# Two-block diffusion transformer with latent attention, pooling and Fourier mixing

A Trainium2 kernel in Tile, and a series of changes to it. Each change is traced through the code, then its result is given.

The kernel keeps the residual stream `x` in SBUF and runs two blocks: latent attention with window pooling, then a two-dimensional Fourier mix, each followed by a squared-ReLU MLP. Most matmuls take fp32 operands split into a rounded high part and a low remainder, so that three products rebuild most of the fp32 precision in PSUM. Weights stream over the SP queue into the four-buffer pool `wp` and are split into tiles `H` and `L`, while most modulation rows are reduced on VectorE by `mod_tile` in steps of `mq`. Nearly all activations share the tag `"a"` of pool `ap`, and matmul outputs share six `mm` and two `ms` PSUM banks. The framework's dependency tracking orders writers and readers, and a slot is reused only when every access to its earlier tile is done.

## The inputs

The reference program's inputs, by name, type and shape:

~~~text
x: float32 [1, 256, 2048]
c: float32 [1, 2048]
ctx: float32 [1, 256, 2048]
c_ctx: float32 [2048]
w_mod: float32 [2, 2048, 12288]
b_mod: float32 [2, 12288]
norm1: float32 [2, 2048]
norm2: float32 [2, 2048]
w_in: float32 [1, 2048, 1856]
q_norm: float32 [1, 512]
w_uq: float32 [1, 512, 1536]
kv_norm: float32 [1, 256]
w_ukv: float32 [1, 256, 2048]
w_pool: float32 [1, 4, 256, 256]
pool_scale: float32 [1, 1024]
w_out_even: float32 [1, 2048, 2048]
w_out_odd: float32 [1, 2048, 2048]
w_mlp1: float32 [2, 2048, 8192]
w_mlp2: float32 [2, 8192, 2048]
final_norm: float32 [2048]
~~~

## The kernel

This version passes the check below.

~~~python
import math
from contextlib import ExitStack
import numpy as np
import concourse.bass as bass
import concourse.tile as tile
from concourse import mybir
from concourse._compat import with_exitstack
F32 = mybir.dt.float32
F32R = mybir.dt.float32r
AF = mybir.ActivationFunctionType
ALU = mybir.AluOpType
AX = mybir.AxisListType
P = 128
T = 256
D = 2048
NB = D // P
DFF = 8192
NH = 8
NP = NH // 2
QR = 512
KVR = 256
EPS = 1e-6
SCALE = 192 ** -0.5
WINDOWS = (2, 4, 8, 16)
V_N1 = (0, 16)
V_N2 = (32, 48)
V_FN = 64
V_QN = 80
V_KN = 84
V_PS = 86
V_BM = (94, 190)
V_END = 286
@with_exitstack
def hybrid_dit(ctx: ExitStack, tc: tile.TileContext, xT, ctxT, c2, cb_in, vecs, wmod_s, wmod0, wmod1,
               w_q, w_kv, w_pl, w_uq, w_ukv, w_pool, w_oe, w_oo, w1, w2,
               rope, invc, ident_in, sel_in, dftc, dftn, out):
    nc = tc.nc
    ctx.enter_context(tc.manual_schedule(engines={mybir.EngineType.SP}))
    cp = ctx.enter_context(tc.tile_pool(name="cp", bufs=1))
    wp = ctx.enter_context(tc.tile_pool(name="wp", bufs=4))
    mp = ctx.enter_context(tc.tile_pool(name="mp", bufs=2))
    hp = ctx.enter_context(tc.tile_pool(name="hp", bufs=4))
    ap = ctx.enter_context(tc.tile_pool(name="ap", bufs=44))
    sp = ctx.enter_context(tc.tile_pool(name="sp", bufs=8))
    sq = ctx.enter_context(tc.tile_pool(name="sq", bufs=2))
    tp = ctx.enter_context(tc.tile_pool(name="tp", bufs=4))
    pp = ctx.enter_context(tc.tile_pool(name="pp", bufs=6, space=bass.MemoryType.PSUM))
    pm = ctx.enter_context(tc.tile_pool(name="pm", bufs=2, space=bass.MemoryType.PSUM))
    def unit(name="u"):
        return ap.tile([P, 512], F32R, name=name, tag="a")
    def funit(name="fu"):
        return ap.tile([P, 512], F32, name=name, tag="a")
    def scr(name="s"):
        return sp.tile([P, T], F32, name=name, tag="s")
    def mmb(name="mm"):
        return pp.tile([P, 512], F32, name=name, tag="mm")
    def msb(name="ms"):
        return pm.tile([P, 512], F32, name=name, tag="ms")
    def tiny(n, name="t"):
        return tp.tile([P, 16], F32, name=name, tag=name)[:, :n]
    def mm(o, l, r, start, stop):
        nc.tensor.matmul(o, l, r, start=start, stop=stop, skip_group_check=True)
    def load(src, n=2048):
        w = wp.tile([P, 2048], F32, name="W", tag="W")
        nc.sync.dma_start(w[:, :n], src)
        return w
    def split(w, lo, n):
        h = hp.tile([P, 1024], F32R, name="H", tag="H")
        l = hp.tile([P, 1024], F32R, name="L", tag="L")
        nc.scalar.copy(h[:, :n], w[:, lo:lo + n])
        nc.vector.tensor_tensor(l[:, :n], w[:, lo:lo + n], h.bitcast(F32)[:, :n], ALU.subtract)
        return h, l
    def weights(src, nk, nn):
        w = load(src, nk * nn)
        per = max(1, 1024 // nn)
        got = []
        for k in range(0, nk, per):
            h, l = split(w, k * nn, min(per, nk - k) * nn)
            for i in range(min(per, nk - k)):
                got.append((h[:, i * nn:(i + 1) * nn], l[:, i * nn:(i + 1) * nn]))
        return got
    def split_act(u, src, n=T):
        nc.scalar.copy(u[:, :n], src)
        nc.vector.tensor_tensor(u[:, n:2 * n], src, u.bitcast(F32)[:, :n], ALU.subtract)
    def gather(ps):
        b = scr("b")
        nc.scalar.copy(b, ps[:, T:])
        s = scr("g")
        nc.vector.tensor_tensor(s, ps[:, :T], b, ALU.add)
        return s
    def mod_tile(src, col):
        w = mp.tile([P, 2048], F32, name="M", tag="M")
        nc.sync.dma_start(w, src)
        nc.vector.scalar_tensor_tensor(w, w, 1.0, cb, ALU.mult, ALU.mult, accum_out=col)
    c2s = cp.tile([P, 32], F32, name="c2s")
    nc.sync.dma_start(c2s, c2)
    vec = cp.tile([P, V_END], F32, name="vec")
    nc.sync.dma_start(vec, vecs)
    one = cp.tile([P, P], F32, name="one")
    nc.gpsimd.memset(one, 1.0)
    ones = {}
    for n in (D, QR, KVR):
        ones[n] = cp.tile([P, 1], F32, name=f"ones{n}")
        nc.gpsimd.memset(ones[n], 1.0 / n)
    ident = cp.tile([P, P], F32, name="ident")
    nc.sync.dma_start(ident, ident_in)
    sel = cp.tile([P, 2], F32, name="sel")
    nc.sync.dma_start(sel, sel_in)
    cb = cp.tile([P, D], F32, name="cb")
    x = cp.tile([P, NB, T], F32, name="x")
    mods = [cp.tile([P, 6, NB], F32, name=f"mods{l}") for l in range(2)]
    cmod = cp.tile([P, 2, NB], F32, name="cmod")
    def column(i):
        return vec[:, i:i + 1]
    csil = cp.tile([P, 2, NB], F32, name="csil")
    nc.scalar.activation(csil.rearrange("p a b -> p (a b)"), c2s, AF.Silu)
    nc.sync.dma_start(cb, cb_in)
    nc.scalar.activation(cb, cb, AF.Silu)
    cstf = funit("cstf").rearrange("p (k s) -> p k s", s=32)
    nc.gpsimd.memset(cstf, 0.0)
    nc.vector.tensor_copy(cstf[:, :, 0], csil[:, 0])
    nc.vector.tensor_copy(cstf[:, :, 1], csil[:, 1])
    cst = [ap.tile([P, 4, P], F32R, name=f"cst{i}", tag="a") for i in range(4)]
    for i in range(4):
        nc.gpsimd.memset(cst[i].bitcast(F32), 0.0)
        for s in range(2):
            nc.scalar.copy(cst[i][:, :, s], csil[:, s, 4 * i:4 * i + 4])
            nc.vector.tensor_tensor(cst[i][:, :, 2 + s], csil[:, s, 4 * i:4 * i + 4],
                                    cst[i].bitcast(F32)[:, :, s], ALU.subtract)
    def start_mod(ng, which):
        row = mmb("mrow")
        for kt in range(4):
            w = load(wmod_s[which * 4 + ng, kt])
            wide = kt % 2
            for lo, n in ((0, 1024), (1024, 512 if wide else 1024)):
                h, l = split(w, lo, n)
                for i in range(n // 512):
                    kb = lo // 512 + i
                    mm(row, cst[kt][:, kb, :], h[:, i * 512:(i + 1) * 512], kt == 0 and kb == 0, False)
                    mm(row, cst[kt][:, kb, :], l[:, i * 512:(i + 1) * 512], False, False)
            if wide:
                mm(row[:32], cstf[:, 4 * kt + 3, :], w[:, 1536:], False, kt == 3)
        rs = funit("rows")
        nc.scalar.copy(rs, row)
        tr = msb("mtr")
        for j in range(4):
            mm(tr[:, 2 * j:2 * j + 2], rs[:, j * P:(j + 1) * P], sel, True, True)
        bias = vec[:, V_BM[0] + which * NB + 4 * ng:V_BM[0] + which * NB + 4 * ng + 4]
        trv = tr[:, :8].rearrange("p (j s) -> p j s", s=2)
        nc.vector.tensor_tensor(mods[0][:, which, 4 * ng:4 * ng + 4], trv[:, :, 0], bias, ALU.add)
        nc.vector.tensor_tensor(cmod[:, which, 4 * ng:4 * ng + 4], trv[:, :, 1], bias, ALU.add)
    def sumsq(acc, src, first):
        if first:
            nc.scalar.square(acc, src)
        else:
            q = scr("q")
            nc.scalar.square(q, src)
            nc.vector.tensor_tensor(acc, acc, q, ALU.add)
    def rstd(acc, n, w=T):
        nb = w // P
        ps = msb("var")
        for b in range(nb):
            mm(ps[:, b:b + 1], acc[:, b * P:(b + 1) * P], ones[n][:, :1], True, True)
        v, s, r, a = tiny(4, "va")[:, :nb], tiny(4, "sd")[:, :nb], tiny(4, "rr")[:, :nb], tiny(4, "nw")[:, :nb]
        nc.vector.tensor_scalar(v, ps[:, :nb], EPS, None, ALU.add)
        nc.scalar.activation(s, v, AF.Sqrt)
        nc.vector.reciprocal(r, s)
        nc.vector.tensor_tensor(a, r, r, ALU.mult)
        nc.vector.tensor_tensor(a, a, v, ALU.mult)
        nc.vector.tensor_scalar(a, a, -0.5, 1.5, ALU.mult, ALU.add)
        nc.vector.tensor_tensor(r, r, a, ALU.mult)
        out = msb("rb")
        for b in range(nb):
            d = scr("dg")[:, :P]
            nc.vector.tensor_scalar(d, ident, r[:, b:b + 1], None, ALU.mult)
            mm(out[:, b * P:(b + 1) * P], one, d, True, True)
        return out[:, :w]
    def modulated(src, r, scol, bcol):
        u = unit("h")
        t = scr("xr")
        nc.vector.scalar_tensor_tensor(t, src, scol, r, ALU.mult, ALU.mult)
        nc.scalar.activation(u[:, :T], t, AF.Identity, bias=bcol)
        nc.vector.scalar_tensor_tensor(u[:, T:], t, bcol, u.bitcast(F32)[:, :T], ALU.add, ALU.subtract)
        return u
    def scales(m, which, norm, lo=0, n=NB):
        v = m[:, which, lo:lo + n]
        nc.vector.scalar_tensor_tensor(v, v, 1.0, vec[:, norm + lo:norm + lo + n], ALU.add, ALU.mult)
    qa = [mmb(f"qa{i}") for i in range(2)]
    ka = [mmb(f"ka{i}") for i in range(3)]
    hx, hc = [], []
    cx = []
    def stream_norms():
        for i in range(4):
            nc.sync.dma_start(x[:, 4 * i:4 * i + 4], xT[:, 4 * i:4 * i + 4])
        for i in range(8):
            cx.append(funit("cx").rearrange("p (a b) -> p a b", b=T))
            nc.sync.dma_start(cx[i], ctxT[:, 2 * i:2 * i + 2])
        accx, accc = scr("acx"), scr("acc")
        for i in range(NB):
            sumsq(accx, x[:, i], i == 0)
        for i in range(NB):
            sumsq(accc, cx[i // 2][:, i % 2], i == 0)
        r = funit("rxc")
        nc.scalar.copy(r[:, :T], rstd(accx, D))
        nc.scalar.copy(r[:, T:], rstd(accc, D))
        return r[:, :T], r[:, T:]
    def latents(ng):
        scales(mods[0], 1, V_N1[0], 4 * ng, 4)
        scales(cmod, 1, V_N1[0], 4 * ng, 4)
        wkv = load(w_kv[ng], 1536)
        wq = load(w_q[ng])
        for half in range(2):
            for k in (4 * ng + 2 * half, 4 * ng + 2 * half + 1):
                hc.append(modulated(cx[k // 2][:, k % 2], rc, cmod[:, 1, k:k + 1], cmod[:, 0, k:k + 1]))
                hx.append(modulated(x[:, k], rx, mods[0][:, 1, k:k + 1], mods[0][:, 0, k:k + 1]))
            h, l = split(wkv, 768 * half, 768)
            for i in range(2):
                k = 4 * ng + 2 * half + i
                for j in range(3):
                    js = slice(i * 384 + j * P, i * 384 + (j + 1) * P)
                    for s, u in enumerate((hc[k], hx[k])):
                        o = ka[j][:, s * T:(s + 1) * T]
                        mm(o, h[:, js], u[:, :T], k == 0 and s == 0, False)
                        mm(o, h[:, js], u[:, T:], False, False)
                        mm(o, l[:, js], u[:, :T], False, k == NB - 1 and s == 1)
            h, l = split(wq, 1024 * half, 1024)
            for i in range(2):
                k = 4 * ng + 2 * half + i
                for j in range(4):
                    js = slice(i * 512 + j * P, i * 512 + (j + 1) * P)
                    o = qa[j // 2][:, (j % 2) * T:(j % 2 + 1) * T]
                    mm(o, h[:, js], hx[k][:, :T], k == 0 and j % 2 == 0, False)
                    mm(o, h[:, js], hx[k][:, T:], False, False)
                    mm(o, l[:, js], hx[k][:, :T], False, k == NB - 1 and j % 2 == 1)
    start_mod(0, 1)
    rx, rc = stream_norms()
    start_mod(0, 0)
    for ng in range(4):
        if ng < 3:
            start_mod(ng + 1, 1)
        latents(ng)
        if ng < 3:
            start_mod(ng + 1, 0)
    ropet = funit("ropet").rearrange("p (a b) -> p a b", b=T)
    nc.sync.dma_start(ropet, rope)
    invt = []
    for i in range(2):
        invt += [t for t in [funit("invt")]]
        nc.sync.dma_start(invt[i].rearrange("p (a b) -> p a b", b=T), invc[:, 2 * i:2 * i + 2])
    acck = funit("acck")
    q = funit("kq")
    nc.scalar.square(acck, ka[0])
    nc.scalar.square(q, ka[1])
    nc.vector.tensor_tensor(acck, acck, q, ALU.add)
    rk = funit("rk")
    nc.scalar.copy(rk, rstd(acck, KVR, 512))
    kvh, kvl = [], []
    for j in range(2):
        f = funit("kvf")
        nc.vector.scalar_tensor_tensor(f, ka[j], column(V_KN + j), rk, ALU.mult, ALU.mult)
        kvh.append(unit("kvh"))
        kvl.append(unit("kvl"))
        nc.scalar.copy(kvh[j], f)
        nc.vector.tensor_tensor(kvl[j], f, kvh[j].bitcast(F32), ALU.subtract)
    accq = scr("accq")
    for j in range(4):
        sumsq(accq, qa[j // 2][:, (j % 2) * T:(j % 2 + 1) * T], j == 0)
    rq = scr("rq")
    nc.scalar.copy(rq, rstd(accq, QR))
    ql = []
    for j in range(4):
        f = scr("qf")
        nc.vector.scalar_tensor_tensor(f, qa[j // 2][:, (j % 2) * T:(j % 2 + 1) * T], column(V_QN + j), rq,
                                       ALU.mult, ALU.mult)
        ql.append(unit("ql"))
        split_act(ql[j], f)
    def rotary(s):
        r = scr("rot")
        nc.vector.stream_shuffle(r, s, list(range(16, 32)) + list(range(16)))
        nc.vector.tensor_tensor(s, s, ropet[:, 0, :], ALU.mult)
        nc.vector.tensor_tensor(r, r, ropet[:, 1, :], ALU.mult)
        nc.vector.tensor_tensor(s, s, r, ALU.add)
    krh, krl = unit("krh"), unit("krl")
    kr = scr("kr")
    nc.scalar.copy(kr, ka[2][:, T:])
    rotary(kr)
    nc.scalar.copy(krh[:, :T], ka[2][:, :T])
    nc.vector.tensor_tensor(krl[:, :T], ka[2][:, :T], krh.bitcast(F32)[:, :T], ALU.subtract)
    nc.scalar.copy(krh[:, T:], kr)
    nc.vector.tensor_tensor(krl[:, T:], kr, krh.bitcast(F32)[:, T:], ALU.subtract)
    def product(ps, wts, j, acts, first, last):
        js = slice(j * P, (j + 1) * P)
        n = len(wts)
        for k in range(n):
            h, l = wts[k]
            mm(ps, h[:, js], acts[k], first and k == 0, False)
            mm(ps[:, T:], l[:, js], acts[k][:, :T], False, last and k == n - 1)
    def narrow(o, wts, j, acts, first, last):
        js = slice(j * P, (j + 1) * P)
        n = len(wts)
        for k in range(n):
            h, l = wts[k]
            mm(o, h[:, js], acts[k][:, :T], first and k == 0, False)
            mm(o, h[:, js], acts[k][:, T:], False, False)
            mm(o, l[:, js], acts[k][:, :T], False, last and k == n - 1)
    def linear(src, kts, acts, evac, half=False, extra=None):
        if half:
            bank = [mmb() for _ in range(2)]
            ps = [bank[j // 2][:, (j % 2) * T:(j % 2 + 1) * T] for j in range(4)]
        else:
            ps = [mmb() for _ in range(4)]
        for i, kt in enumerate(kts):
            wts = weights(src(kt), 4, 512)
            if extra:
                extra()
            for k in (0, 2):
                first, last = i == 0 and k == 0, i == len(kts) - 1 and k == 2
                for j in range(4):
                    part = acts[4 * kt + k:4 * kt + k + 2]
                    if half:
                        narrow(ps[j], wts[k:k + 2], j, part, first and j % 2 == 0, last and j % 2 == 1)
                    else:
                        product(ps[j], wts[k:k + 2], j, part, first, last)
                    if last:
                        evac(j, ps[j])
    attn = []
    def project(pr):
        wuq = weights(w_uq[pr], 4, 384)
        wkv = weights(w_ukv[pr], 2, 512)
        qn, kn, vt = [], [], []
        ps = mmb("qn")
        pr_ = mmb("qr")
        narrow(pr_[:, :T], wuq, 2, ql, True, True)
        for j in range(2):
            o = ps[:, j * T:(j + 1) * T]
            narrow(o, wuq, j, ql, j == 0, j == 1)
            qn.append(unit("qn"))
        for j in range(2):
            split_act(qn[j], ps[:, j * T:(j + 1) * T])
        s = scr("qrs")
        nc.scalar.copy(s, pr_[:, :T])
        rotary(s)
        qr = unit("qr")
        split_act(qr, s)
        for j in range(2):
            js = slice(j * P, (j + 1) * P)
            ps = mmb("kn")
            for k in range(2):
                h, l = wkv[k]
                mm(ps, h[:, js], kvh[k], k == 0, False)
                mm(ps, h[:, js], kvl[k], False, False)
                mm(ps, l[:, js], kvh[k], False, k == 1)
            kh, kl = unit("knh"), unit("knl")
            nc.scalar.copy(kh, ps)
            nc.vector.tensor_tensor(kl, ps, kh.bitcast(F32), ALU.subtract)
            kn.append((kh, kl))
        for tb in range(2):
            ps = mmb("v")
            for half in range(2):
                ts = slice((2 * tb + half) * P, (2 * tb + half + 1) * P)
                o = ps[:, half * T:(half + 1) * T]
                for k in range(2):
                    h, l = wkv[k]
                    mm(o, kvh[k][:, ts], h[:, T:], k == 0 and half == 0, False)
                    mm(o, kvl[k][:, ts], h[:, T:], False, False)
                    mm(o, kvh[k][:, ts], l[:, T:], False, k == 1 and half == 1)
            vh, vl = unit("vh"), unit("vl")
            nc.scalar.copy(vh, ps)
            nc.vector.tensor_tensor(vl, ps, vh.bitcast(F32), ALU.subtract)
            vt.append((vh, vl))
        return qn, qr, kn, vt
    def attend(pr, proj):
        qn, qr, kn, vt = proj
        for j in range(2):
            rows = slice(j * 64, (j + 1) * 64)
            kh, kl = kn[j]
            pt = []
            for qb in range(2):
                qh, qlo = slice(qb * P, (qb + 1) * P), slice(T + qb * P, T + (qb + 1) * P)
                ps = mmb("sc")
                mm(ps, qn[j][:, qh], kh, True, False)
                mm(ps, qn[j][:, qh], kl, False, False)
                mm(ps, qn[j][:, qlo], kh, False, False)
                mm(ps, qr[rows, qh], krh[rows], False, False)
                mm(ps, qr[rows, qh], krl[rows], False, False)
                mm(ps, qr[rows, qlo], krh[rows], False, True)
                mx, sm, rs = tiny(1, "mx"), tiny(1, "sm"), tiny(1, "rc")
                nc.vector.reduce_max(mx, ps, axis=AX.X)
                nc.vector.tensor_scalar(mx, mx, -SCALE, None, ALU.mult)
                p = funit("p")
                nc.scalar.activation(p, ps, AF.Exp, bias=mx, scale=SCALE, accum_out=sm)
                nc.vector.reciprocal(rs, sm)
                nc.scalar.mul(p, p, rs)
                pt.append(p)
            po = mmb("pv")
            for kk in range(2):
                tr = msb("tr")
                for half in range(2):
                    for qb in range(2):
                        kb = 2 * kk + half
                        nc.tensor.transpose(tr[:, half * T + qb * P:half * T + (qb + 1) * P],
                                            pt[qb][:, kb * P:(kb + 1) * P], ident)
                for half in range(2):
                    u = unit("pu")
                    split_act(u, tr[:, half * T:(half + 1) * T])
                    vh, vl = vt[kk]
                    vs = slice(half * T + j * P, half * T + (j + 1) * P)
                    mm(po[:, :T], vh[:, vs], u[:, :T], kk == 0 and half == 0, False)
                    mm(po[:, :T], vh[:, vs], u[:, T:], False, False)
                    mm(po[:, :T], vl[:, vs], u[:, :T], False, kk == 1 and half == 1)
            o = unit("at")
            split_act(o, po[:, :T])
            attn.append(o)
    pooled = []
    def pool_in(half):
        def evac(j, ps):
            pad = funit("pad")
            nc.gpsimd.memset(pad[:, :16], 0.0)
            nc.gpsimd.memset(pad[:, 16 + T:32 + T], 0.0)
            nc.scalar.copy(pad[:, 16:16 + T], ps)
            g = 2 * half + j // 2
            cur, lo, hi, d = pad, 0, 32 + T, 1
            while d < WINDOWS[g]:
                nxt = funit("win")
                a, b = (1, 0) if d == 1 else (d // 2, d // 2)
                lo, hi = lo + a, hi - b
                nc.vector.tensor_tensor(nxt[:, lo:hi], cur[:, lo - a:hi - a], cur[:, lo + b:hi + b], ALU.add)
                cur = nxt
                d *= 2
            m = scr("mean")
            nc.vector.tensor_tensor(m, cur[:, 16:16 + T], invt[g // 2][:, (g % 2) * T:(g % 2 + 1) * T], ALU.mult)
            nc.vector.tensor_tensor(m, m, pad[:, 16:16 + T], ALU.subtract)
            u = unit("pl")
            split_act(u, m)
            pooled.append(u)
        linear(lambda kt: w_pl[half, kt], range(4), hx, evac, half=True, extra=lambda: mq.step(R))
    mixed = []
    def pool_out():
        wts = weights(w_pool, 8, 256)
        for g in range(4):
            ps = mmb("po")
            for j in range(2):
                narrow(ps[:, j * T:(j + 1) * T], wts[2 * g:2 * g + 2], j, pooled[2 * g:2 * g + 2], j == 0, j == 1)
            for j in range(2):
                u = unit("mx")
                sc, o = column(V_PS + 2 * g + j), ps[:, j * T:(j + 1) * T]
                nc.scalar.mul(u[:, :T], o, sc)
                nc.vector.scalar_tensor_tensor(u[:, T:], o, sc, u.bitcast(F32)[:, :T], ALU.mult, ALU.subtract)
                mixed.append(u)
    class Mods:
        def __init__(self):
            self.todo = []
            self.due = 0.0
        def add(self, l, which, norm=None):
            src = wmod0[which - 2] if l == 0 else wmod1[which]
            for j in range(NB):
                self.todo.append((l, which, norm, j, src[j]))
        def step(self, n=1.0):
            self.due += n
            while self.due >= 1 and self.todo:
                self.due -= 1
                l, which, norm, j, src = self.todo.pop(0)
                mod_tile(src, mods[l][:, which, j:j + 1])
                if j == NB - 1:
                    v = mods[l][:, which]
                    b = V_BM[l] + which * NB
                    nc.vector.tensor_tensor(v, v, vec[:, b:b + NB], ALU.add)
                    if norm is not None:
                        scales(mods[l], which, norm)
    mq = Mods()
    mq.add(0, 2)
    mq.add(0, 4, V_N2[0])
    mq.add(0, 3)
    R = 1.45
    def residual(l, which, stats, half=False):
        def at(ng):
            def evac(j, ps):
                i = 4 * ng + j
                g = mods[l][:, which, i:i + 1]
                if not half:
                    t = scr("rt")
                    nc.scalar.mul(t, ps[:, T:], g)
                nc.vector.scalar_tensor_tensor(x[:, i], ps[:, :T], g, x[:, i], ALU.mult, ALU.add)
                if not half:
                    nc.vector.tensor_tensor(x[:, i], x[:, i], t, ALU.add)
                if stats is not None:
                    sumsq(stats, x[:, i], i == 0)
            return evac
        return at
    def renorm(acc, l, wsc, wsh):
        r = rstd(acc, D)
        return [modulated(x[:, i], r, mods[l][:, wsc, i:i + 1], mods[l][:, wsh, i:i + 1]) for i in range(NB)]
    def stat(name):
        return sq.tile([P, T], F32, name=name, tag="st")
    def out_pool(ng):
        linear(lambda kt: w_oe[ng, kt], (2, 3), [None] * 8 + mixed, residual(0, 2, None, True)(ng), half=True,
               extra=lambda: mq.step(R))
    pool_in(0)
    pool_in(1)
    pj = project(0)
    mq.step(2 * R)
    pool_out()
    mq.step(R)
    out_pool(0)
    for pr in range(NP):
        attend(pr, pj)
        if pr < NP - 1:
            pj = project(pr + 1)
            mq.step(2 * R)
            out_pool(pr + 1)
    acc = stat("acc0")
    for ng in range(4):
        linear(lambda kt: w_oe[ng, kt], (0, 1), attn, residual(0, 2, acc, True)(ng), half=True,
               extra=lambda: mq.step(R))
    mq.step(99)
    h = renorm(acc, 0, 4, 3)
    def mlp(l, h, acc, every):
        gate = residual(l, 5, acc)
        part = residual(l, 5, None)
        count = [0]
        def extra():
            count[0] += 1
            mq.step(1 if count[0] <= NB else every)
        for ch in range(4):
            hid = []
            def evac(j, ps):
                s = gather(ps)
                r, f = scr("rl"), scr("hd")
                nc.scalar.activation(r, s, AF.Relu)
                nc.scalar.square(f, r)
                u = unit("hid")
                nc.scalar.copy(u[:, :T], f)
                nc.vector.tensor_tensor(u[:, T:], f, u.bitcast(F32)[:, :T], ALU.subtract)
                hid.append(u)
            for ng in range(4):
                linear(lambda kt: w1[l, 4 * ch + ng, kt], range(4), h, evac, extra=extra)
            for ng in range(4):
                linear(lambda kt: w2[l, ch, ng, kt], range(4), hid, (gate if ch == 3 else part)(ng), extra=extra)
    mq.add(0, 5)
    mq.add(1, 1, V_N1[1])
    mq.add(1, 0)
    mq.add(1, 2)
    mq.add(1, 4, V_N2[1])
    mq.add(1, 3)
    acc = stat("acc1")
    mlp(0, h, acc, 0.6)
    wc = load(dftc)
    cw = []
    for i in range(4):
        ch_, cl_ = unit("ch"), unit("cl")
        nc.scalar.copy(ch_, wc[:, i * 512:(i + 1) * 512])
        nc.vector.tensor_tensor(cl_, wc[:, i * 512:(i + 1) * 512], ch_.bitcast(F32), ALU.subtract)
        cw.append((ch_, cl_))
    wn = load(dftn, 1024)
    pos = []
    for i in range(4):
        u = unit("pos")
        split_act(u, wn[:, i * T:(i + 1) * T])
        pos.append(u)
    h = renorm(acc, 1, 1, 0)
    freq = []
    for g in range(4):
        st = []
        for th in range(2):
            hs, ls = slice(th * P, (th + 1) * P), slice(T + th * P, T + (th + 1) * P)
            ps = mmb("f1")
            for k in range(4):
                u = h[4 * g + k]
                wh, wl = cw[k]
                mm(ps, u[:, hs], wh, k == 0, False)
                mm(ps, u[:, hs], wl, False, False)
                mm(ps, u[:, ls], wh, False, k == 3)
            ah = hp.tile([P, 640], F32R, name="ah", tag="H")
            al = hp.tile([P, 640], F32R, name="al", tag="L")
            nc.scalar.copy(ah[:, :512], ps)
            nc.scalar.copy(ah[:, 513:640], ps[:, 1:P])
            nc.scalar.copy(ah[:, 512:513], ps[:, 256:257])
            nc.vector.tensor_tensor(al[:, :512], ps, ah.bitcast(F32)[:, :512], ALU.subtract)
            nc.vector.tensor_copy(al[:, 513:640], al.bitcast(F32)[:, 1:P])
            nc.vector.tensor_copy(al[:, 512:513], al.bitcast(F32)[:, 256:257])
            nc.vector.memset(ah.bitcast(F32)[:, 256:257], 0.0)
            nc.vector.memset(al.bitcast(F32)[:, 256:257], 0.0)
            st.append((ah, al))
        def stage2(o, lo, which, first):
            for th in range(2):
                ah, al = st[th]
                u = pos[2 * which + th]
                ls = slice(lo, lo + P)
                mm(o, ah[:, ls], u[:, :T], first and th == 0, False)
                mm(o, ah[:, ls], u[:, T:], False, False)
                mm(o, al[:, ls], u[:, :T], False, th == 1)
        p0, p1, pmx = mmb("p0"), mmb("p1"), mmb("pmx")
        stage2(p0[:, :T], 0, 0, True)
        stage2(p0[:, T:], 256, 1, False)
        stage2(pmx[:, :T], 512, 0, True)
        stage2(p1[:, :T], 128, 0, True)
        stage2(p1[:, T:], 384, 1, False)
        q0, q1 = scr("q0"), scr("q1")
        nc.scalar.copy(q0, p0[:, T:])
        nc.scalar.copy(q1, p1[:, T:])
        for a, b, op in ((p0, q0, ALU.subtract), (p1, q1, ALU.subtract), (pmx, q0, ALU.add), (p1, q1, ALU.add)):
            f = scr("ff")
            nc.vector.tensor_tensor(f, a[:, :T], b, op)
            u = unit("fr")
            split_act(u, f)
            freq.append(u)
    acc = stat("acc2")
    ev = residual(1, 2, acc)
    for ng in range(4):
        linear(lambda kt: w_oo[ng, kt], range(4), freq, ev(ng), extra=lambda: mq.step(1))
    mq.step(99)
    h = renorm(acc, 1, 4, 3)
    mq.add(1, 5)
    acc = stat("acc3")
    mlp(1, h, acc, 1)
    r = rstd(acc, D)
    for i in range(NB):
        o = scr("o")
        nc.vector.scalar_tensor_tensor(o, x[:, i], column(V_FN + i), r, ALU.mult, ALU.mult)
        nc.sync.dma_start(out[:, i], o)
def _cols(v):
    return v.reshape(-1, P).T
def _pack(w, nn=512, nk=4):
    k, n = w.shape
    t = w.reshape(k // (P * nk), nk, P, n // nn, nn).transpose(3, 0, 2, 1, 4)
    return np.ascontiguousarray(t).reshape(n // nn, k // (P * nk), P, nk * nn)
def _tables():
    n = np.arange(T)
    inv = 10000.0 ** (-2.0 * np.arange(16) / 32)
    inv = inv.astype(np.float32)
    ang = np.concatenate([np.tile((n // 64)[:, None].astype(np.float32) * inv, (1, 2)),
                          np.tile((n % 64)[:, None].astype(np.float32) * inv, (1, 2))], 1)
    sign = np.tile(np.repeat([-1.0, 1.0], 16), 2)
    rope = np.stack([np.tile(np.cos(ang).T, (2, 1)), np.tile((np.sin(ang) * sign).T, (2, 1))], 1)
    cnt = []
    for w in WINDOWS:
        lo, hi = np.clip(n - w // 2, 0, T), np.clip(n + w // 2, 0, T)
        cnt.append(1.0 / (hi - lo))
    invc = np.broadcast_to(np.stack(cnt)[None], (P, 4, T))
    c = np.arange(512)[:, None].astype(np.float64)
    k = np.arange(512)[None]
    dft = np.where(k <= 256, np.cos(2 * np.pi * ((c * k) % 512) / 512),
                   np.sin(2 * np.pi * ((c * (k - 256)) % 512) / 512))
    dftc = dft.reshape(4, P, 512).transpose(1, 0, 2).reshape(P, 2048)
    a = 2 * np.pi * (np.outer(n, n) % T) / T
    s = 1.0 / math.sqrt(T * 512)
    dftn = np.stack([np.cos(a) * s, np.sin(a) * s]).reshape(2, 2, P, T).transpose(2, 0, 1, 3).reshape(P, 1024)
    sel = np.zeros((P, 2))
    sel[:4] = [[1, 0], [0, 1], [1, 0], [0, 1]]
    return [np.ascontiguousarray(t, dtype=np.float32) for t in (rope, invc, np.eye(P), sel, dftc, dftn)]
def _layout(x, c, ctx, c_ctx, w_mod, b_mod, norm1, norm2, w_in, q_norm, w_uq, kv_norm, w_ukv,
            w_pool, pool_scale, w_out_even, w_out_odd, w_mlp1, w_mlp2, final_norm):
    a = {}
    a["xT"] = x[0].T.reshape(NB, P, T).transpose(1, 0, 2)
    a["ctxT"] = ctx[0].T.reshape(NB, P, T).transpose(1, 0, 2)
    a["c2"] = np.concatenate([_cols(c[0]), _cols(c_ctx)], 1)
    a["cb"] = np.broadcast_to(c, (P, D))
    a["vecs"] = np.concatenate([_cols(v) for v in (
        norm1[0], norm1[1], norm2[0], norm2[1], final_norm, q_norm[0], kv_norm[0], pool_scale[0],
        b_mod[0], b_mod[1])], 1)
    a["wmod_s"] = _pack(w_mod[0][:, :2 * D])
    a["wmod0"] = w_mod[0][:, 2 * D:].T.reshape(4, NB, P, D)
    a["wmod1"] = w_mod[1].T.reshape(6, NB, P, D)
    wi = w_in[0]
    a["w_q"] = _pack(wi[:, :512])[0]
    a["w_kv"] = _pack(np.concatenate([wi[:, 512:832], wi[:, 768:832]], 1), 384)[0]
    a["w_pl"] = _pack(wi[:, 832:])
    uq = w_uq[0].reshape(QR, NP, 2, 192)
    uq = np.concatenate([uq[..., :128].reshape(QR, NP, 256), uq[..., 128:].reshape(QR, NP, 128)], 2)
    a["w_uq"] = _pack(uq.reshape(QR, NP * 384), 384)[:, 0]
    ukv = w_ukv[0].reshape(KVR, NP, 2, 2, 128).transpose(0, 1, 3, 2, 4).reshape(KVR, NP * 512)
    a["w_ukv"] = _pack(ukv, 512, 2)[:, 0]
    a["w_pool"] = w_pool[0].reshape(8, P, 256).transpose(1, 0, 2).reshape(P, 2048)
    a["w_oe"] = _pack(w_out_even[0])
    f = np.arange(P)
    perm = np.concatenate([g * 512 + np.concatenate([f, P + f, np.where(f == 0, 256, 512 - f), 384 - f])
                           for g in range(4)])
    a["w_oo"] = _pack(w_out_odd[0][perm])
    a["w1"] = np.stack([_pack(w_mlp1[l]) for l in range(2)])
    a["w2"] = np.stack([np.stack([_pack(w_mlp2[l][i * D:(i + 1) * D]) for i in range(4)]) for l in range(2)])
    for name, t in zip(("rope", "invc", "ident", "sel", "dftc", "dftn"), _tables()):
        a[name] = t
    return {n: np.ascontiguousarray(t) for n, t in a.items()}
def kernel(**inputs):
    import concourse.bacc as _bacc
    from concourse.bass_utils import run_bass_kernel_spmd as _run
    arrays = _layout(**{n: np.asarray(t) for n, t in inputs.items()})
    nc = _bacc.Bacc("TRN2", target_bir_lowering=False, num_devices=1)
    args = [nc.dram_tensor(f"in_{n}", t.shape, mybir.dt.from_np(t.dtype), kind="ExternalInput").ap()
            for n, t in arrays.items()]
    args.append(nc.dram_tensor("out_t", (P, NB, T), F32, kind="ExternalOutput").ap())
    with tile.TileContext(nc) as tc:
        hybrid_dit(tc, *args)
    r = _run(nc, [{f"in_{n}": t for n, t in arrays.items()}], core_ids=[0])
    got = r.results[0]["out_t"].reshape(P, NB, T)
    return np.ascontiguousarray(got.transpose(1, 0, 2).reshape(D, T).T).reshape(1, T, D)
~~~

## The check

Each version is built for the chip and then run in the instruction-level simulator with its race detector on. The run must end, and the outputs must be finite and agree with the reference within bounds. A version can fail by a data race (a PSUM bank conflict among them), a semaphore race, a deadlock, NaN or inf, wrong values, a read of memory that it has not written, or a refusal by the build. The simulator fills memory that was never written with NaN and refuses most reads of bytes that still belong to an earlier tile. Tile gives a tile its slot at its first write; tiles of one tag take their slots in the order in which the code first writes them, while other ready work may be reordered; a deadlock over slots is found when the kernel is built.

## Change 1, to the kernel above

~~~diff
--- before.py
+++ after.py
@@ -40,7 +40,7 @@
     wp = ctx.enter_context(tc.tile_pool(name="wp", bufs=4))
     mp = ctx.enter_context(tc.tile_pool(name="mp", bufs=2))
     hp = ctx.enter_context(tc.tile_pool(name="hp", bufs=4))
-    ap = ctx.enter_context(tc.tile_pool(name="ap", bufs=44))
+    ap = ctx.enter_context(tc.tile_pool(name="ap", bufs=42))
     sp = ctx.enter_context(tc.tile_pool(name="sp", bufs=8))
     sq = ctx.enter_context(tc.tile_pool(name="sq", bufs=2))
     tp = ctx.enter_context(tc.tile_pool(name="tp", bufs=4))
@@ -252,8 +252,7 @@
     nc.scalar.square(acck, ka[0])
     nc.scalar.square(q, ka[1])
     nc.vector.tensor_tensor(acck, acck, q, ALU.add)
-    rk = funit("rk")
-    nc.scalar.copy(rk, rstd(acck, KVR, 512))
+    rk = rstd(acck, KVR, 512)
     kvh, kvl = [], []
     for j in range(2):
         f = funit("kvf")
@@ -265,8 +264,7 @@
     accq = scr("accq")
     for j in range(4):
         sumsq(accq, qa[j // 2][:, (j % 2) * T:(j % 2 + 1) * T], j == 0)
-    rq = scr("rq")
-    nc.scalar.copy(rq, rstd(accq, QR))
+    rq = rstd(accq, QR)
     ql = []
     for j in range(4):
         f = scr("qf")
@@ -413,14 +411,19 @@
             attn.append(o)
     pooled = []
     def pool_in(half):
+        us = []
         def evac(j, ps):
             pad = funit("pad")
             nc.gpsimd.memset(pad[:, :16], 0.0)
             nc.gpsimd.memset(pad[:, 16 + T:32 + T], 0.0)
             nc.scalar.copy(pad[:, 16:16 + T], ps)
+            us.append(pad)
+        linear(lambda kt: w_pl[half, kt], range(4), hx, evac, half=True, extra=lambda: mq.step(R))
+        for j, pad in enumerate(us):
             g = 2 * half + j // 2
+            w = WINDOWS[g]
             cur, lo, hi, d = pad, 0, 32 + T, 1
-            while d < WINDOWS[g]:
+            while d < w:
                 nxt = funit("win")
                 a, b = (1, 0) if d == 1 else (d // 2, d // 2)
                 lo, hi = lo + a, hi - b
@@ -433,7 +436,6 @@
             u = unit("pl")
             split_act(u, m)
             pooled.append(u)
-        linear(lambda kt: w_pl[half, kt], range(4), hx, evac, half=True, extra=lambda: mq.step(R))
     mixed = []
     def pool_out():
         wts = weights(w_pool, 8, 256)
~~~

The change lowers `ap` from 44 to 42 buffers, uses the PSUM results of `rstd` directly as `rk` and `rq` without SBUF copies, and moves the window sums of `pool_in` after its `linear` call. Two things are to be checked: whether 42 slots of tag `"a"` cover the four `pad` tiles held together, and whether each `scalar_tensor_tensor` reading `rk` or `rq` has at most one PSUM tensor input.

When `pool_in(0)` starts, tag `"a"` holds 16 `hx` tiles, `ropet`, two `invt`, two `kvh`, two `kvl`, four `ql`, `krh` and `krl`: 29. Four `pad` tiles make 33, two `win` tiles at a time make 35, and each `pl` follows the last read of its `pad`. In `pool_in(1)`, `invt[0]` is gone and four `pl` are present, so the pads bring the count to 36 at most. The 42 slots cover this.

`rstd` returns `out[:, :w]` of `out = msb("rb")`, a PSUM tile of pool `pm`, and `rk` is now that view. `ka[j]` comes from `mmb`, also PSUM. So `nc.vector.scalar_tensor_tensor(f, ka[j], column(V_KN + j), rk, ALU.mult, ALU.mult)` has two PSUM tensor inputs. The Trainium skill's page "PSUM — Partial Sum Buffer" allows a VectorE instruction one, and states that the chip reads a second as zeros.

The loop that multiplies `qa` by `rq` has the same fault. It stands after the `kvf` loop, so the build stops first at `rk` with j = 0.

Verdict: the build refuses it.

Result: the version was refused by the build.

~~~text
AssertionError: scalar_tensor_tensor: in0 and in1 cannot both be in PSUM; an instruction reads at most one non-scalar input from PSUM (copy one to SBUF first)
  line 695, in kernel: hybrid_dit(tc, *args)
  line 259, in hybrid_dit: nc.vector.scalar_tensor_tensor(f, ka[j], column(V_KN + j), rk, ALU.mult, ALU.mult)
~~~

## Change 2, to the kernel above

This one passes the check and is taken as given; some later changes start from it.

~~~diff
--- before.py
+++ after.py
@@ -40,7 +40,7 @@
     wp = ctx.enter_context(tc.tile_pool(name="wp", bufs=4))
     mp = ctx.enter_context(tc.tile_pool(name="mp", bufs=2))
     hp = ctx.enter_context(tc.tile_pool(name="hp", bufs=4))
-    ap = ctx.enter_context(tc.tile_pool(name="ap", bufs=44))
+    ap = ctx.enter_context(tc.tile_pool(name="ap", bufs=42))
     sp = ctx.enter_context(tc.tile_pool(name="sp", bufs=8))
     sq = ctx.enter_context(tc.tile_pool(name="sq", bufs=2))
     tp = ctx.enter_context(tc.tile_pool(name="tp", bufs=4))
~~~

## Change 3, to the kernel above

~~~diff
--- before.py
+++ after.py
@@ -472,6 +472,22 @@
     mq.add(0, 4, V_N2[0])
     mq.add(0, 3)
     R = 1.45
+    pool_in(0)
+    pj = project(0)
+    mq.step(2 * R)
+    pj2 = project(1)
+    mq.step(2 * R)
+    attend(0, pj)
+    pool_in(1)
+    attend(1, pj2)
+    pj = project(2)
+    mq.step(2 * R)
+    attend(2, pj)
+    pool_out()
+    mq.step(R)
+    pj = project(3)
+    mq.step(2 * R)
+    attend(3, pj)
     def residual(l, which, stats, half=False):
         def at(ng):
             def evac(j, ps):
~~~

The change inserts a sequence of `pool_in`, `project`, `attend` and `pool_out` calls before `residual` and keeps the later calls as they are. Two things are to be checked: whether `out_pool` and the final `linear` calls index the right entries of `mixed` and `attn` after the lists are filled twice, and whether 44 `ap` slots hold `hx`, `pooled`, `pj` and `pj2` together until `attend(0, pj)` releases some.

The inserted calls put eight tiles in `mixed` and eight in `attn`, in head and window order; the retained calls append eight more to each. `out_pool` uses `[None] * 8 + mixed` with kt 2 and 3, indices 8 to 15, which are `mixed[0]` to `mixed[7]`. The final `linear` uses kt 0 and 1, which are `attn[0]` to `attn[7]`. These are the right entries.

Before the insertion tag `"a"` holds 16 `hx`, `ropet`, two `invt`, two `kvh`, two `kvl`, four `ql`, `krh` and `krl`: 29. `pool_in(0)` leaves four `pl`, and the retained `pool_in(0)` keeps `invt[0]` live: 33. `project(0)` adds 11, which makes 44 of 44.

`project(1)` then needs a slot for `qn`. Its PSUM tiles `qn`, two `kn` and two `v` hold five `mm` banks until copied into tiles of `"a"`. The first `sc` of `attend(0, pj)` takes the sixth, and its `Exp` needs `p`, a later tile of `"a"`. The second `sc` finds no bank. Every remaining reader of the 44 tiles needs that bank or a later one, so the circle closes.

Verdict: it deadlocks.

Result: the version deadlocked.

~~~text
DeadlockException: Deadlock detected!
Tile qn_2271 (needed by I-2285, InstTensorCopy from kernel.py::83) is waiting for a slot of tag 'a' of pool 'ap' (bufs=44); all of that tag's slots are held by h_1239, h_1249, h_1327, h_1337, h_1501, h_1511, h_1589, h_1599, h_555, h_565, h_643, h_653, h_897, h_907, h_985, h_995, invt_1674, invt_1676, knh_2171, knh_2182, knl_2172, knl_2183, krh_1780, krl_1781, kvh_1716, kvh_1722, kvl_1717, kvl_1723, pl_2033, pl_2051, pl_2071, pl_2091, ql_1762, ql_1767, ql_1772, ql_1777, qn_2136, qn_2149, qr_2161, ropet_1672, vh_2199, vh_2216, vl_2200, vl_2217.
Tile sc_2380 (needed by I-2381, InstMatmult from kernel.py::62) is waiting for a slot of tag 'mm' of pool 'pp' (bufs=6); all of that tag's slots are held by kn_2299, kn_2310, qn_2245, sc_2364, v_2321, v_2338.
[cut]
~~~

## Change 4, on top of change 2

~~~diff
--- before.py
+++ after.py
@@ -40,7 +40,7 @@
     wp = ctx.enter_context(tc.tile_pool(name="wp", bufs=4))
     mp = ctx.enter_context(tc.tile_pool(name="mp", bufs=2))
     hp = ctx.enter_context(tc.tile_pool(name="hp", bufs=4))
-    ap = ctx.enter_context(tc.tile_pool(name="ap", bufs=42))
+    ap = ctx.enter_context(tc.tile_pool(name="ap", bufs=45))
     sp = ctx.enter_context(tc.tile_pool(name="sp", bufs=8))
     sq = ctx.enter_context(tc.tile_pool(name="sq", bufs=2))
     tp = ctx.enter_context(tc.tile_pool(name="tp", bufs=4))
~~~

The change raises the buffer count of the `ap` pool from 42 to 45, which adds three tiles of 2 KiB per partition. Two things are to be checked: whether `ap` at 45 buffers and the other SBUF pools together fit in the usable bytes of a partition, and whether tiles of tag `"a"` still reuse a slot only after the last access to its earlier tile.

The SBUF pools are opened in the order `cp`, `wp`, `mp`, `hp`, `ap`, `sp`, `sq`, `tp`. In bytes per partition, `cp` takes 27,916: `x` 16,384, `cb` 8,192, `vec` 1,144, `one` and `ident` 512 each, two `mods` 384 each, `c2s`, `cmod` and `csil` 128 each, and 20 for `sel` and `ones`. `wp` takes 32,768, `mp` 16,384, `hp` 32,768 for tags `H` and `L`, `sp` 8,192 and `sq` 2,048. At 45 buffers `ap` takes 92,160. The sum is 212,236.

The Trainium skill's page "SBUF — State Buffer" gives 224 KiB active less 16 KiB of descriptor scratch, about 208 KiB or 212,992 bytes. At most 756 remain. `tp` has seven tags, `va`, `sd`, `rr`, `nw`, `mx`, `sm` and `rc`, each with four buffers of 64 bytes: 1,792. It does not fit, even before padding.

Slot reuse is untouched: a tile of tag `"a"` still takes its slot at its first write, after all accesses to the earlier tile. That rule never comes into play, since `tp` cannot be placed.

Verdict: the build refuses it.

Result: the version was refused by the build.

~~~text
ValueError: Not enough space for pool "tp" with 1.75 kb per partition, max_allocated=0 in MemoryType.SB. There was 0.46875 kb per partition left
  Pool allocated at kernel.py:46
  line 693, in kernel: hybrid_dit(tc, *args)
~~~

## Change 5, on top of change 2

~~~diff
--- before.py
+++ after.py
@@ -413,14 +413,19 @@
             attn.append(o)
     pooled = []
     def pool_in(half):
+        us = []
         def evac(j, ps):
             pad = funit("pad")
             nc.gpsimd.memset(pad[:, :16], 0.0)
             nc.gpsimd.memset(pad[:, 16 + T:32 + T], 0.0)
             nc.scalar.copy(pad[:, 16:16 + T], ps)
+            us.append(pad)
+        linear(lambda kt: w_pl[half, kt], range(4), hx, evac, half=True, extra=lambda: mq.step(R))
+        for j, pad in enumerate(us):
             g = 2 * half + j // 2
+            w = WINDOWS[g]
             cur, lo, hi, d = pad, 0, 32 + T, 1
-            while d < WINDOWS[g]:
+            while d < w:
                 nxt = funit("win")
                 a, b = (1, 0) if d == 1 else (d // 2, d // 2)
                 lo, hi = lo + a, hi - b
@@ -472,6 +477,22 @@
     mq.add(0, 4, V_N2[0])
     mq.add(0, 3)
     R = 1.45
+    pool_in(0)
+    pj = project(0)
+    mq.step(2 * R)
+    pj2 = project(1)
+    mq.step(2 * R)
+    attend(0, pj)
+    pool_in(1)
+    attend(1, pj2)
+    pj = project(2)
+    mq.step(2 * R)
+    attend(2, pj)
+    pool_out()
+    mq.step(R)
+    pj = project(3)
+    mq.step(2 * R)
+    attend(3, pj)
     def residual(l, which, stats, half=False):
         def at(ng):
             def evac(j, ps):
@@ -492,26 +513,11 @@
         return [modulated(x[:, i], r, mods[l][:, wsc, i:i + 1], mods[l][:, wsh, i:i + 1]) for i in range(NB)]
     def stat(name):
         return sq.tile([P, T], F32, name=name, tag="st")
-    def out_pool(ng):
-        linear(lambda kt: w_oe[ng, kt], (2, 3), [None] * 8 + mixed, residual(0, 2, None, True)(ng), half=True,
-               extra=lambda: mq.step(R))
-    pool_in(0)
-    pool_in(1)
-    pj = project(0)
-    mq.step(2 * R)
-    pool_out()
-    mq.step(R)
-    out_pool(0)
-    for pr in range(NP):
-        attend(pr, pj)
-        if pr < NP - 1:
-            pj = project(pr + 1)
-            mq.step(2 * R)
-            out_pool(pr + 1)
     acc = stat("acc0")
+    ev = residual(0, 2, acc, True)
+    feats = attn + mixed
     for ng in range(4):
-        linear(lambda kt: w_oe[ng, kt], (0, 1), attn, residual(0, 2, acc, True)(ng), half=True,
-               extra=lambda: mq.step(R))
+        linear(lambda kt: w_oe[ng, kt], (2, 3, 0, 1), feats, ev(ng), half=True, extra=lambda: mq.step(R))
     mq.step(99)
     h = renorm(acc, 0, 4, 3)
     def mlp(l, h, acc, every):
~~~

The change puts a new `linear` call and then the window sums of `pool_in` before its old `linear` call, which stays, interleaves `project`, `attend` and the pooling in a new order, and replaces `out_pool` by one `linear` over `feats` per `ng`. Two things are to be checked: whether 42 `ap` slots hold `hx`, `pooled`, `pj` and `pj2` until `attend(0, pj)` frees some, and whether `mods[0][:, 2]` is complete before `ev` reads it.

The four `pad` tiles of the old `linear` call are never read, so each is released once written. After `pool_in(0)`, tag `"a"` holds 16 `hx`, which the later `pool_in(1)` still reads, `ropet`, `invt[1]`, two `kvh`, two `kvl`, four `ql`, `krh`, `krl` and four `pl`: 32. `project(0)` writes two `qn`, `qr`, two `knh`, two `knl`, two `vh` and two `vl`: 11. The tenth takes slot 42, and the second `vl` waits.

Its PSUM tile `v` keeps one `mm` bank. `project(1)` fills `qn`, two `kn` and two `v`, five more banks, whose copies need tiles of `"a"` after that `vl`; its `qr` bank is freed by the copy to `s`. All six banks are held, so the first `sc` of `attend(0, pj)` gets none. The matmuls of `pool_in(1)` that would release `hx`, and those of `project(2)` and `pool_out`, take banks after that `sc`. Nothing frees a slot for `vl`, and the circle closes.

The other place holds: the `mq.step` calls before `ev`, eight in each `pool_in`, total 36.25, so 36 entries are done in code order, and the first 16 complete `mods[0][:, 2]` with its bias.

Verdict: it deadlocks.

Result: the version deadlocked.

~~~text
DeadlockException: Deadlock detected!
Tile vl_2485 (needed by I-2487, InstTensorTensor from kernel.py::369) is waiting for a slot of tag 'a' of pool 'ap' (bufs=42); all of that tag's slots are held by h_1239, h_1249, h_1327, h_1337, h_1501, h_1511, h_1589, h_1599, h_555, h_565, h_643, h_653, h_897, h_907, h_985, h_995, invt_1676, knh_2439, knh_2450, knl_2440, knl_2451, krh_1780, krl_1781, kvh_1716, kvh_1722, kvl_1717, kvl_1723, pl_2063, pl_2071, pl_2081, pl_2091, ql_1762, ql_1767, ql_1772, ql_1777, qn_2404, qn_2417, qr_2429, ropet_1672, vh_2467, vh_2484, vl_2468.
Tile sc_2633 (needed by I-2634, InstMatmult from kernel.py::62) is waiting for a slot of tag 'mm' of pool 'pp' (bufs=6); all of that tag's slots are held by kn_2567, kn_2578, qn_2513, v_2471, v_2589, v_2606.
[cut]
~~~
